# A change to a kernel

A Trainium2 kernel in Tile. Each change is traced through the code before it is run; then its result is given, and at the end why.

## The inputs

From the reference program:

~~~python
D_MODEL = 2048
BATCH = 1
SEQ = 256
DEPTH = 1
N_MEM = 256
MLSTM_WIDTH = D_MODEL // 2
MLSTM_HEADS = 4
MLSTM_HEAD_DIM = MLSTM_WIDTH // MLSTM_HEADS
MLSTM_CHUNK = 64
CONV_WIDTH = 4
ATTN_WIDTH = D_MODEL - MLSTM_WIDTH
ATTN_HEAD_DIM = 128
ATTN_HEADS = ATTN_WIDTH // ATTN_HEAD_DIM
DILATED_PATTERNS = ((128, 1), (512, 4), (2048, 16))
ATTN_BLOCK = 128
REL_BUCKETS = 32
REL_MAX_DISTANCE = 2048
XATTN_HEADS = 4
XATTN_HEAD_DIM = D_MODEL // XATTN_HEADS
FFN_HIDDEN = -(-8 * D_MODEL // (3 * 256)) * 256
DEEPNORM_ALPHA = (2 * DEPTH) ** 0.25
DEEPNORM_BETA = (8 * DEPTH) ** -0.25
LN_EPS = 1e-5
IN_SPLITS = (MLSTM_WIDTH, MLSTM_WIDTH, MLSTM_WIDTH, MLSTM_WIDTH, MLSTM_HEADS, MLSTM_HEADS,
             ATTN_WIDTH, ATTN_WIDTH, ATTN_WIDTH)
IN_WIDTH = sum(IN_SPLITS)
kernel_name = "hymba_mlstm_dilated_attn_deepnorm"
_drawn_inputs = setup_inputs
def setup_inputs(seed: int = 0) -> dict:
    key = jax.random.key(seed)
    ks = jax.random.split(key, 24)
    nrm = lambda k, shape, scale: jax.random.normal(k, shape, jnp.float32) * scale
    beta = DEEPNORM_BETA
    col_scales = (1.0, 1.0, beta, 1.0, 1.0, 1.0, 1.0, 1.0, beta)
    col_scale = jnp.concatenate([jnp.full((n,), s, jnp.float32) for n, s in zip(IN_SPLITS, col_scales)])
    x = nrm(ks[0], (BATCH, SEQ, D_MODEL), 1.0)
    mem = nrm(ks[1], (BATCH, N_MEM, D_MODEL), 1.0)
    w_in = nrm(ks[2], (DEPTH, D_MODEL, IN_WIDTH), D_MODEL ** -0.5) * col_scale
    forget_init = jnp.tile(jnp.linspace(3.0, 6.0, MLSTM_HEADS, dtype=jnp.float32)[None], (DEPTH, 1))
    gate_b = jnp.concatenate([nrm(ks[3], (DEPTH, MLSTM_HEADS), 0.1),
                              forget_init + nrm(ks[4], (DEPTH, MLSTM_HEADS), 0.1)], axis=-1)
    conv_w = nrm(ks[5], (DEPTH, CONV_WIDTH, 2 * MLSTM_WIDTH), CONV_WIDTH ** -0.5)
    conv_b = nrm(ks[6], (DEPTH, 2 * MLSTM_WIDTH), 0.02)
    mh_g = 1.0 + nrm(ks[7], (DEPTH, MLSTM_WIDTH), 0.02)
    rel_bias = nrm(ks[8], (REL_BUCKETS, ATTN_HEADS), 0.5)
    w_out = nrm(ks[9], (DEPTH, D_MODEL, D_MODEL), D_MODEL ** -0.5) * beta
    xq = nrm(ks[10], (DEPTH, D_MODEL, D_MODEL), D_MODEL ** -0.5)
    xk = nrm(ks[11], (DEPTH, D_MODEL, D_MODEL), D_MODEL ** -0.5)
    xv = nrm(ks[12], (DEPTH, D_MODEL, D_MODEL), D_MODEL ** -0.5) * beta
    xo = nrm(ks[13], (DEPTH, D_MODEL, D_MODEL), D_MODEL ** -0.5) * beta
    w1 = nrm(ks[14], (DEPTH, D_MODEL, FFN_HIDDEN), D_MODEL ** -0.5)
    w3 = nrm(ks[15], (DEPTH, D_MODEL, FFN_HIDDEN), D_MODEL ** -0.5)
    w2 = nrm(ks[16], (DEPTH, FFN_HIDDEN, D_MODEL), FFN_HIDDEN ** -0.5) * beta
    ln_g = 1.0 + nrm(ks[17], (DEPTH, 3, D_MODEL), 0.02)
    ln_b = nrm(ks[18], (DEPTH, 3, D_MODEL), 0.02)
    return {"x": x, "mem": mem, "w_in": w_in, "gate_b": gate_b, "conv_w": conv_w, "conv_b": conv_b,
            "mh_g": mh_g, "rel_bias": rel_bias, "w_out": w_out, "xq": xq, "xk": xk, "xv": xv,
            "xo": xo, "w1": w1, "w3": w3, "w2": w2, "ln_g": ln_g, "ln_b": ln_b}
def setup_inputs(seed=0):
    import zlib
    import numpy as np
    out = dict(_drawn_inputs(seed))
    spreads = {}
    factors = {'conv_b': 8.0, 'mh_g': 8.0, 'rel_bias': 3.089}
    for name, (base, spread) in spreads.items():
        noise = np.random.default_rng([zlib.crc32(name.encode()), seed]).standard_normal(out[name].shape)
        drawn = base * np.exp(spread * noise) if base else spread * noise
        out[name] = __import__('jax').numpy.asarray(drawn.astype(out[name].dtype))
    for name, factor in factors.items():
        out[name] = (out[name] * factor).astype(out[name].dtype)
    return out
~~~

## The kernel

This version passes the check below. Parts that the changes do not touch are left out, as marked.

~~~python
import math
from contextlib import ExitStack
import numpy as np
import concourse.bass as bass
import concourse.tile as tile
from concourse import mybir
from concourse._compat import with_exitstack
from concourse.masks import make_identity
F32 = mybir.dt.float32
F32R = mybir.dt.float32r
ACT = mybir.ActivationFunctionType
ALU = mybir.AluOpType
AX = mybir.AxisListType
PSUM = bass.MemoryType.PSUM
DRAM = bass.MemoryType.DRAM
P = 128
D = 2048
S = 256
KT = D // P
FFN = 5632
HT = FFN // P
MH, MD = 4, 256
AH, AD = 8, 128
XH, XD = 4, 512
BUCKETS = 32
MAX_DIST = 2048
ALPHA = 2.0 ** 0.25
EPS = 1e-5
NEG = -1.0e30
U = 2 * S - 1
W = 1024
NSLOT, RAW, SPLIT = 34, 3, 5
LAG, HEAD, POOLED, LAG2 = 6, 8, 5, 8
WARM = 2
SEVENS = (2, 4, 6, 8, 10, 13, 15, 17)
VALUES = (1, 4, 6)
MIXED = (2, 4, 6)
PLANS = {g: [0, 1, (2,), 3, (4,), 5, (6,), 7] for g in range(2, FFN // 256, 2)} | {2: [0, 1, (2,), 3, (4,), 5, 6, 7]}
PLAN_A = [0, 1, 3, (2,), (4,), 5, (6,), 7, (8,), (10,), 9, 11]
# ... lines 40 to 45 stand in the diff
QM, KM, VM, OM, GI, QA, KA, VA = 0, 1024, 2048, 3072, 4096, 4104, 5128, 6152
QK_GROUPS = [QA, KA, QA + 512, KA + 512, QM, KM, QM + 512, KM + 512]
V_GROUPS = [VA, VM, OM]
@with_exitstack
def decoder_layer(ctx: ExitStack, tc: tile.TileContext, A):
    nc = tc.nc
    V, SC, G, T = nc.vector, nc.scalar, nc.gpsimd, nc.tensor
    CONV = V
    const = ctx.enter_context(tc.tile_pool(name="const", bufs=1))
    up = ctx.enter_context(tc.tile_pool(name="up", bufs=1))
    wp = ctx.enter_context(tc.tile_pool(name="wp", bufs=SPLIT))
    small = ctx.enter_context(tc.tile_pool(name="small", bufs=4))
    pg = ctx.enter_context(tc.tile_pool(name="pg", bufs=5, space=PSUM))
    ps = ctx.enter_context(tc.tile_pool(name="ps", bufs=3, space=PSUM))
    dram = ctx.enter_context(tc.tile_pool(name="dram", bufs=1, space=DRAM))
    free_slots = list(range(NSLOT))
    free_halves = []
    held = {}
    def big(name, dt=F32R):
        i = free_slots.pop(0)
        t = up.tile([P, 1024], dt, tag=f"u{i}", name=name)
        held[id(t)] = (i, t)
        return t
    def slot(name):
        if len(free_halves) < 3 and free_slots:
            t = big(name, F32)
            i, _ = held.pop(id(t))
            pair = {"i": i, "free": 2}
            for c in range(2):
                free_halves.append((t[:, c * 512 : (c + 1) * 512], pair))
        t, pair = free_halves.pop(0)
# ... lines 77 to 79 left out
    def free(*tiles):
        for t in tiles:
            where, _ = held.pop(id(t))
            if isinstance(where, int):
                free_slots.append(where)
                continue
            where["free"] += 1
            if where["free"] == 2:
                free_halves[:] = [x for x in free_halves if x[1] is not where]
                free_slots.append(where["i"])
            else:
                free_halves.append((t, where))
    def bank(name):
        return pg.tile([P, 512], F32, tag="g", name=name)
    def sbank(name):
        return ps.tile([P, 512], F32, tag="s", name=name)
    def as_f32(t):
        return t.bitcast(F32)
    latest = {}
    def split(hi, lo, src):
        SC.copy(hi, src)
        latest["lo"] = V.tensor_tensor(out=lo, in0=src, in1=as_f32(hi), op=ALU.subtract).ins
    def upper_part(hi, lo, src):
        SC.copy(hi, src)
        return lambda: V.tensor_tensor(out=lo, in0=src, in1=as_f32(hi), op=ALU.subtract)
    def split_rows(src, name):
        t = big(name)
        split(t[:, :512], t[:, 512:], src)
        return t
    class Operand:
        def __init__(self, name):
            self.name, self.parts, self.mixed = name, {}, {}
        def views(self, j):
            if j not in self.parts:
                self.parts[j] = big(f"{self.name}{j}")
            v = self.parts[j].rearrange("p (s x t) -> p s x t", s=2, x=2)
            return v[:, :, 0], v[:, :, 1]
        def put(self, j, src):
            split(*self.views(j), src.rearrange("p (s t) -> p s t", s=2))
        def mix(self, j, src):
            d = slot(f"{self.name}d{j}")
            a11, a21, a12, a22 = (src[:, i * P : (i + 1) * P] for i in range(4))
            s1, s3, s2, s4 = (d[:, i * P : (i + 1) * P] for i in range(4))
            V.tensor_tensor(out=s1, in0=a21, in1=a22, op=ALU.subtract)
# ... lines 124 to 128 left out
        def mix_again(self, j):
            r = slot(f"{self.name}r{j}")
            hi, lo = (as_f32(v) for v in self.views(j))
            V.tensor_tensor(out=r.rearrange("p (s t) -> p s t", s=2), in0=hi, in1=lo, op=ALU.add)
            self.mix(j, r)
            free(r)
# ... lines 135 to 141 left out
        def free(self, j):
            free(self.parts.pop(j))
            if j in self.mixed:
                free(self.mixed.pop(j))
        def get(self, kt, x, a=0, n=S):
            at = (kt % 2) * 512 + x * S + a
            return self.parts[kt // 2][:, at : at + n]
# ... lines 149 to 158 left out
    def fetch(src, name):
        def get(b):
            w = wp.tile([P, 2, W], F32, tag="w", name=f"{name}w{b}", bufs=RAW)
            nc.sync.dma_start(out=w, in_=src[b])
            return w
        return get
    def fetch_pair(src, name):
        def get(b):
            w = wp.tile([P, 2, W], F32, tag="w", name=f"{name}w{b}", bufs=RAW)
            for c in range(2):
                nc.sync.dma_start(
                    out=w[:, :, c * 512 : (c + 1) * 512],
                    in_=src[c][b // 2][:, b % 2].rearrange("p (s c) -> p s c", s=2),
                )
            return w
        return get
    def plain(get, b, name, kept=()):
# ... lines 176 to 186 left out
    def weights(src, n, name, load=None):
# ... lines 188 to 223 left out
        banks = token_banks(name)
# ... lines 225 to 238 left out
        V.tensor_tensor(out=t2[:, :512], in0=t[:, :512], in1=q[:, 3], op=ALU.add)
        V.tensor_tensor(out=t2[:, 512:], in0=t2[:, :512], in1=q[:, 2], op=ALU.add)
        for to, x, n in (("P1", w[:, 0], 1), (("P2", "P3"), w[:, 1], 2), (("P5", "P7"), t, 2), (("Q6", "Q4"), t2, 2)):
# ... lines 242 to 248 left out
    def gemm_seven(op, get, nkt, name, plan, early, order=None, kept=range(0), last=False, leave=False, between=None):
        order = order or list(range(nkt))
        of = {i: bank(f"{name}{i}") for i in ("P2", "P3", "Q4", "E", "P1")}
        of |= {i: sbank(f"{name}{i}") for i in ("P5", "P7", "Q6")}
        banks = [[of["P2"], of["P3"]], [of["Q4"], of["E"]]]
# ... lines 254 to 259 left out
        def tile_products(m, n, wh, wl, cols=range(2)):
# ... lines 261 to 268 left out
        behind = []
# ... lines 270 to 292 left out
        def rest():
            for c in range(2):
                for n, wh, wl in behind:
                    yield tile_products(1, n, wh, wl, (c,))
            for n, wh, wl in behind:
                free(wh, wl)
                if last and n % 2:
                    op.free(order[n] // 2)
        if leave:
            return banks, rest()
        for _ in rest():
            pass
        return banks
    class Stream:
        def __init__(self, ahead):
            self.ahead, self.tiles, self.work = ahead, [], {}
        def tile(self, prepare, first, second=None):
            self.tiles.append((prepare, first, second))
            return len(self.tiles) - 1
        def at(self, t, place, f, *args):
            self.work.setdefault((t, place), []).append((f, args))
        def run(self):
            waiting = iter(self.tiles)
            def upper():
                tile = next(waiting, None)
                return tile[0]() if tile else lambda: None
            def do(t, place):
                for f, args in self.work.pop((t, place), ()):
                    f(*args)
            for _ in range(self.ahead):
                upper()()
            for t, (_, first, second) in enumerate(self.tiles):
# ... lines 325 to 334 left out
            for t, place in sorted(self.work):
                do(t, place)
    class Group:
        turns = 0
        def __init__(self, stream, op, get, name, plan, order=None, last=False, kept=()):
            self.op, self.get, self.name, self.last, self.kept, self.behind = op, get, name, last, kept, []
            self.order = order or list(range(2 * len(plan)))
            self.begun, self.w, self.of = set(), {}, None
            self.final = [b for b in plan if isinstance(b, int)][-1]
            self.final7 = [b for b in plan if not isinstance(b, int)][-1][0]
            self.begin = len(stream.tiles)
            for step in plan:
                (self.plain if isinstance(step, int) else self.seven)(stream, step)
            self.end = len(stream.tiles) - 1
        def banks(self):
            return [[self.of[i] for i in pair] for pair in (("P2", "P3"), ("Q4", "E"))]
        def product(self, to, lhsT, rhs, end):
            if self.of is None:
                names = ("P2", "P3", "Q4", "E", "P1")
                n = Group.turns % 5
                Group.turns += 1
                self.of = {i: bank(f"{self.name}{i}") for i in names[n:] + names[:n]}
                self.of |= {i: sbank(f"{self.name}{i}") for i in ("P5", "P7", "Q6")}
            T.matmul(self.of[to], lhsT, rhs, start=to not in self.begun, stop=end)
            self.begun.add(to)
        def plain(self, stream, b):
            for i in range(2):
                n, parts = 2 * b + i, []
                def prepare(i=i, n=n, parts=parts):
                    if i == 0:
                        self.w[b] = self.get(b)
                    if n in self.kept:
                        parts += [big(f"{self.name}{x}{n}") for x in "hl"]
                    else:
                        parts += [wp.tile([P, W], F32R, tag=f"w{x}", name=f"{self.name}{x}{n}") for x in "hl"]
                    return upper_part(*parts, self.w[b][:, i])
                def products(m, cols=range(2), n=n, parts=parts):
                    wh, wl = parts
                    xh, xl = (self.op.get(self.order[n], x, m * P, P) for x in (0, 1))
                    to = (("P2", "P3"), ("Q4", "E"))[m]
                    for c in cols:
                        cs = slice(c * 512, (c + 1) * 512)
                        self.product(to[c], xh, wh[:, cs], False)
# ... lines 378 to 383 stand in the diff
                    stream.tile(prepare, lambda p=products: p(0))
                    self.behind.append(lambda c, p=products: p(1, (c,)))
                else:
                    stream.tile(prepare, lambda p=products: p(0), lambda p=products: p(1))
        def seven(self, stream, step):
            (b,) = step
            j, s = self.order[2 * b] // 2, {}
            def into(parts, x, n=2):
                parts += [wp.tile([P, W], F32R, tag=f"w{i}", name=f"{self.name}{i}{b}") for i in "hl"]
                return upper_part(*(p[:, : 512 * n] for p in parts), x[:, : 512 * n])
            def one(parts):
                s["w"], s["t"] = self.get(b), big(f"{self.name}t{b}", F32)
                s["q"] = s["w"].rearrange("p i (c n) -> p (i c) n", c=2)
# ... lines 397 to 401 left out
            def two(parts):
                s["t2"] = big(f"{self.name}s{b}", F32)
                V.tensor_tensor(out=s["t2"][:, :512], in0=s["t"][:, :512], in1=s["q"][:, 3], op=ALU.add)
                return into(parts, s["w"][:, 1])
            def three(parts):
# ... lines 407 to 412 left out
            for prepare, to in ((one, ("P1",)), (two, ("P2", "P3")), (three, ("P5", "P7")), (four, ("Q6", "Q4"))):
                parts = []
                def products(to=to, parts=parts):
                    wh, wl = parts
                    for i, k in enumerate(to):
                        cs = slice(i * 512, (i + 1) * 512)
# ... lines 419 to 422 left out
                    if self.last and "Q4" in to:
                        self.op.free(j)
                t = stream.tile(lambda f=prepare, p=parts: f(p), products)
            if b == self.final7:
                self.first7 = t
    class FeatureGroup:
        def __init__(self, stream, op, src, name, load=None, last=False):
            self.name, self.rows, self.banks, self.t = name, [], [], {}
            self.op, self.src, self.load, self.last, self.w = op, src, load, last, {}
            self.begin = len(stream.tiles)
            for n in range(KT // 2):
# ... lines 434 to 437 left out
            self.end = len(stream.tiles) - 1
            for j in range(2):
                for c in range(2):
                    stream.at(self.end, 2, self.evacuate, j, c)
# ... lines 442 to 449 left out
        def products(self, n, parts):
# ... lines 451 to 453 left out
            order = [(f, s) for f in range(4) for s in range(2)]
            if n == 0:
                order.sort(key=lambda x: x[1])
            for f, s in order:
                kt, cs = 2 * n + s, slice(s * 512 + f * P, s * 512 + (f + 1) * P)
                end, b = kt == KT - 1, self.banks[f]
                T.matmul(b, wh[:, cs], self.op.both(kt), start=kt == 0, stop=end, skip_group_check=True)
                T.matmul(b[:, :S], wl[:, cs], self.op.get(kt, 0), start=False, stop=end, skip_group_check=True)
# ... lines 462 to 472 left out
    def gemm_features(op, src, name, load=None, last=False):
        banks = [bank(f"{name}b{f}") for f in range(4)]
        for n, wh, wl in weights(src, KT // 2, name, load):
            order = [(f, s) for f in range(4) for s in range(2)]
            if n == 0:
                order.sort(key=lambda x: x[1])
            for f, s in order:
                kt, cs = 2 * n + s, slice(s * 512 + f * P, s * 512 + (f + 1) * P)
                end = kt == KT - 1
# ... lines 482 to 488 left out
    def features(banks, name):
# ... lines 490 to 499 left out
    def turned(rows, j, name):
        pt = sbank(name)
        for s in range(2):
            for m in range(2):
                at = (2 * j + s) * P
                T.transpose(pt[:, s * S + m * P : s * S + (m + 1) * P], rows[m][:, at : at + P], ident)
        return pt
    ident = const.tile([P, P], F32, tag="ident", name="ident")
# ... lines 508 to 515 left out
    for _ in range(WARM):
# ... lines 517 to 522 left out
    def bias_table():
# ... lines 524 to 535 left out
        rows = dram.tile([P, AH * U], F32, tag="rows", name="rows")
# ... lines 537 to 551 left out
    yT = Operand("yT")
    class Head:
        def __init__(self, h, operands, pair):
            self.h, self.operands, self.pair = h, operands, pair
        def scores(self):
            q, k, self.v = self.operands()
            sc = self.sc = sbank(f"sc{self.h}")
            T.matmul(sc[:, :256], q[:, P:], k, start=True, stop=True)
            T.matmul(sc[:, 256:384], q[:, :P], k[:, :P], start=True, stop=True)
        def exponents(self):
# ... lines 562 to 566 left out
            st = self.st = small.tile([P, 6], F32, tag="ast", name=f"ast{self.h}")
# ... lines 568 to 573 left out
        def weigh(self):
            e, st = self.e, self.st
            V.reciprocal(st[:, 4:6], st[:, 2:4])
            for i, cs in enumerate((slice(0, 256), slice(256, 384))):
                V.tensor_scalar(
                    out=e[:, cs], in0=e[:, cs], scalar1=st[:, 4 + i : 5 + i], scalar2=None, op0=ALU.mult
                )
        def turn(self):
            e, pt = self.e, sbank(f"pt{self.h}")
            T.transpose(pt[:, 0:128], e[:, 256:384], ident)
            T.transpose(pt[:, 128:256], e[:, 0:128], ident)
            T.transpose(pt[:, 256:384], e[:, 128:256], ident)
            pT = self.pT = slot(f"apT{self.h}")
            SC.copy(pT[:, :384], pt[:, :384])
            free(e)
        def values(self):
            s, pT, v = self.h % 2, self.pT, self.v
            if s == 0:
                self.pair["po"] = sbank(f"po{self.h}")
            o = self.pair["po"][:, s * S : (s + 1) * S]
            T.matmul(o, v[0], pT[:, :256], start=True, stop=False)
            T.matmul(o[:, P:], v[1], pT[:, 256:384], start=False, stop=True)
            free(pT)
        def take(self):
            if self.h % 2:
                yT.put(4 + self.h // 2, self.pair["po"])
        def place(self, t):
            for dt, where, f in (
                (0, 0, self.scores), (0, 3, self.exponents), (1, 4, self.weigh), (3, 0, self.turn),
                (4, 0, self.values), (4, 4, self.take),
            ):
                mix.at(t + dt, where, f)
# ... lines 606 to 653 left out
            cols = self.cols = const.tile([P, 4, MH], F32, tag="cols", name="cols")
# ... lines 655 to 670 left out
        def place(self, t):
            for dt, where, f in (
                (0, 0, self.products), (1, 3, self.logs), (2, 4, self.shift), (4, 3, self.maxima),
                (6, 0, self.columns),
            ):
                mix.at(t + dt, where, f)
            for h in range(MH):
                mix.at(t + 8 + h, 3, self.exponents, h)
    class Convolved:
        def __init__(self, raw, ft, name):
            self.raw, self.ft, self.name = raw, ft, name
# ... lines 682 to 702 left out
        def place(self, t):
            mix.at(t, 4, self.half, 0)
            mix.at(t + 1, 4, self.half, 1)
            mix.at(t + 2, 3, self.tanh)
            mix.at(t + 2, 4, self.gate)
    class Memory:
        def __init__(self, h, q, k):
            self.h, self.q, self.k = h, q, k
# ... lines 711 to 720 left out
        def weigh(self):
            w, e = slot(f"mw{self.h}"), gates.es[self.h]
            V.scalar_tensor_tensor(
                out=w[:, :384], in0=self.sc[:, :384], scalar=MD ** -0.5 / 4.0, in1=e[:, :384],
                op0=ALU.mult, op1=ALU.mult,
            )
            free(e)
            self.w = w
        def values(self):
            h, w = self.h, self.w
            hb, dn = self.hb, self.dn = sbank(f"mh{h}"), sbank(f"md{h}")
            vh = [vm[r][h // 2][:, h % 2 * MD : (h % 2 + 1) * MD] for r in range(2)]
            steps = ((0, 0, 0), (1, 0, S), (1, 1, P))
            for n, (m, r, at) in enumerate(steps):
                for o, x in ((hb[:, m * MD : (m + 1) * MD], vh[r]), (dn[:, m : m + 1], ones)):
                    T.matmul(o, w[:, at : at + P], x, start=n == 0, stop=n != 1, skip_group_check=True)
            free(w)
# ... lines 738 to 764 left out
        def turn(self):
            pt = self.pt = sbank(f"mpt{self.h}")
# ... lines 767 to 773 left out
        def take(self):
            yT.put(self.h, self.pt)
        def place(self, t):
            for dt, where, f in (
                (0, 0, self.scores), (0, 4, self.weigh), (2, 0, self.values), (2, 4, self.norm),
                (3, 3, self.scale), (5, 0, self.turn), (5, 4, self.take),
            ):
                mix.at(t + dt, where, f)
# ... lines 782 to 790 left out
    def add(m, g, banks, scale=ALPHA, cols=range(2)):
        for c in cols:
            t = z[m][2 * g + c]
            V.scalar_tensor_tensor(out=t, in0=t, scalar=scale, in1=banks[m][c], op0=ALU.mult, op1=ALU.add)
    def into_z(g, scale):
# ... lines 796 to 809 left out
    def into_rows(rows, name):
# ... lines 811 to 822 left out
    def whole(rows, banks):
        for m in range(2):
            for c in range(2):
                V.tensor_tensor(out=rows[m][c], in0=rows[m][c], in1=banks[m][c], op=ALU.add)
    class Norm:
        def __init__(self, i, name):
            self.name = name
            self.g, self.b = load_row(A["ln_g"][i], name + "g"), load_row(A["ln_b"][i], name + "b")
            self.st = [small.tile([P, 4, 6], F32, tag=f"lst{m}", name=f"{name}st{m}", bufs=2) for m in range(2)]
        def add(self, m, g, banks, stats=True, scale=ALPHA):
            add(m, g, banks, scale)
            if stats:
                for c in (2 * g, 2 * g + 1):
                    self.stats(m, c)
        def stats(self, m, c):
            V.bn_stats(out=self.st[m][:, c], in_=z[m][c])
        def scales(self, m):
            mv = small.tile([P, 2], F32, tag="lmv", name=f"{self.name}mv{m}")
            V.bn_aggr(out=mv, in_=self.st[m].rearrange("p a b -> p (a b)"))
            r = small.tile([P, 2], F32, tag="lr", name=f"{self.name}r{m}")
            V.tensor_scalar(out=r[:, 0:1], in0=mv[:, 1:2], scalar1=EPS, scalar2=None, op0=ALU.add)
            G.tensor_tensor(out=r[:, 1:2], in0=r[:, 0:1], in1=mhalf, op=ALU.pow)
            return mv[:, 0:1], r[:, 1:2]
        def finish(self, m, stats=False):
# ... lines 847 to 849 left out
            mean, scale = self.scales(m)
# ... lines 851 to 861 left out
        def rest(self):
# ... lines 863 to 870 left out
        def end(self):
            free(*self.g, *self.b)
    def turn(m, t, name):
        pt = sbank(name)
        for i in range(4):
            T.transpose(pt[:, i * P : (i + 1) * P], t[:, i * P : (i + 1) * P], ident)
        return pt
    def scaled(pt, j0, cols, name):
        y = slot(name)
        for i in range(4):
            kt = 2 * j0 + i
            SC.activation(
                y[:, i * P : (i + 1) * P], pt[:, i * P : (i + 1) * P], ACT.Identity,
                scale=cols[:, 0, kt : kt + 1], bias=cols[:, 1, kt : kt + 1],
            )
        return y
    def parts_of(op, j0, m, y):
        for j in range(2):
            hi, lo = (x[:, :, m * P : (m + 1) * P] for x in op.views(j0 + j))
# ... lines 890 to 907 left out
    V.tensor_tensor(out=gw2[:, :, 32:40], in0=gw, in1=as_f32(gw2[:, :, :8]), op=ALU.subtract)
    for j in MIXED_X:
        xT.mix_again(j)
    mix, gates = Stream(4), Gates()
    def rows_group(i, plan, rows):
        group = Group(mix, xT, fetch(A["w_v"][i], f"v{i}"), f"v{i}", plan)
        def whole(m, c):
            r = rows[m][c]
            V.tensor_tensor(out=r, in0=r, in1=group.banks()[m][c], op=ALU.add)
        mix.at(group.first7 + EARLY, 4, lambda: into_rows(rows, f"v{i}r")(group.of))
        for m in range(2):
            for c in range(2):
                mix.at(group.end, 1 + m, whole, m, c)
        return group
    def features_group(i, last=False):
        return FeatureGroup(mix, xT, A["w_qk"][i], f"i{i}", last=last)
    def convolve(group, first, x, *starts):
        out = []
        for j, t in enumerate(starts):
            c = Convolved(lambda j=j: group.rows[j], first + 2 * j, f"{x}{j}")
            c.place(t)
            out.append(c)
        return out
    def heads(h0, qk, c, starts):
        for h, t in zip(range(h0, h0 + 4), starts):
# ... lines 933 to 938 left out
            Head(h, operands, pair).place(t)
            if h % 2:
                mix.at(t + 1, 2, lambda j=h % 4 // 2: free(*qk(j)))
# ... lines 942 to 944 left out
    heads(0, lambda j: (qk0[j], qk0[2 + j]), 0, [i2.begin + ATT + 4 * h for h in range(4)])
    gates.place(i2.begin + GATES)
    i4, i5 = features_group(4), features_group(5)
    heads(4, lambda j: (i2.rows[j], i3.rows[j]), 1, [i4.begin + ATT + 4 * h for h in range(4)])
    q0 = convolve(i4, 0, "q", i5.begin + 1, i5.begin + 4)
    v1 = rows_group(1, PLAN_V[1], vm)
    mix.at(i5.end + ATT + 2, 2, lambda: free(*va[0], *va[1]))
    v2 = rows_group(2, PLAN_V[2], gate)
    def load_gates():
        for c in range(2):
            t = slot(f"mg{c}")
            mg.append(t)
            nc.sync.dma_start(out=t, in_=A["mh_g"][c : c + 1, :].to_broadcast([P, 512]))
    def halve_gates():
        for t in mg:
            V.tensor_scalar(out=t, in0=t, scalar1=0.5, scalar2=None, op0=ALU.mult)
    def gated(m, c):
        t = gate[m][c]
        SC.activation(t, t, ACT.Tanh, scale=0.5)
        V.scalar_tensor_tensor(out=t, in0=t, scalar=1.0, in1=mg[c], op0=ALU.add, op1=ALU.mult)
    mix.at(v1.end, 3, load_gates)
    mix.at(v2.begin + 3, 3, halve_gates)
    i6, i7 = features_group(6), features_group(7, last=True)
    for c in range(2):
        for m in range(2):
            mix.at(i6.begin + c, 4, gated, m, c)
    mix.at(i6.begin + 2, 4, lambda: free(*mg))
    k0 = convolve(i5, 8, "k", v1.begin + 1, i6.begin + 1)
    for h in range(2):
        Memory(h, q0[h], k0[h]).place(i6.begin + MEM + 6 * h)
    memT, kx = Operand("mT"), Operand("kx")
    mem_raw = {}
    def fetch_mem(j):
        mem_raw[j] = slot(f"mTraw{j}")
        nc.sync.dma_start(out=mem_raw[j], in_=A["memT"][j])
    def load_mem(j):
        if j in mem_raw:
            memT.put(j, mem_raw[j])
            free(mem_raw.pop(j))
    for j in range(KT // 2):
        mix.at(i7.begin + MEMT + j, 0, fetch_mem, j)
    def keys_group(g):
        group = FeatureGroup(mix, memT, A["xk"][g], f"xk{g}", load_mem)
        def take(j):
            kx.put(2 * g + j, group.rows[j])
            free(group.rows[j])
        for j in range(2):
            mix.at(group.end + 1 + j, 4, take, j)
        return group
    xk0, xk1 = keys_group(0), keys_group(1)
    q1 = convolve(i6, 4, "q", i7.begin + 1, i7.begin + 4)
    k1 = convolve(i7, 12, "k", xk0.begin + 1, xk0.begin + 4)
    for h in range(2):
        Memory(2 + h, q1[h], k1[h]).place(xk0.begin + MEM2 + 5 * h)
    lt, lrow, lp = const.tile([P, 2, KT], F32, tag="lt", name="lt"), [], []
    def load_norm():
        lrow.append(slot("lrow"))
        for i, x in enumerate(("ln_g", "ln_b")):
            nc.sync.dma_start(
                out=lrow[0][:KT, i * P : (i + 1) * P], in_=A[x][1].rearrange("c (i p) -> (c i) p", p=P)
            )
    def turn_norm():
        lp = sbank("ltp")
        for i in range(2):
            T.transpose(lp[:, i * KT : (i + 1) * KT], lrow[0][:KT, i * P : (i + 1) * P], ident[:KT, :KT])
        V.tensor_copy(lt.rearrange("p a k -> p (a k)"), lp[:, : 2 * KT])
        free(lrow[0])
# ... lines 1012 to 1134 stand in the diff
        if n % 2 == 0:
            w0[n // 2] = f0(n // 2)
        if n < POOLED:
            wh, wl = (wp.tile([P, W], F32R, tag=f"w{x}", name=f"f0{x}{n}") for x in "hl")
        else:
            wh, wl = big(f"f0h{n}"), big(f"f0l{n}")
        SC.copy(wh, w0[n // 2][:, n % 2])
        return wh, wl
    def lower(n):
        wh, wl = head[n]
        V.tensor_tensor(out=wl, in0=w0[n // 2][:, n % 2], in1=as_f32(wh), op=ALU.subtract)
    def normal(m, c):
        y = scaled(turns.pop((m, c)), 2 * c, lt, f"x2y{m}{c}")
        p = list(parts_of(x2, 2 * c, m, y))
        for hi, _, v in p:
            SC.copy(hi, v)
        ys[m, c] = y, p
    def normal_low(m, c):
        y, p = ys.pop((m, c))
        for hi, lo, v in p:
            V.tensor_tensor(out=lo, in0=v, in1=as_f32(hi), op=ALU.subtract)
# ... lines 1156 to 1162 stand in the diff
        for n in ns:
            token_products(x2, banks0, m, n, *head[n], False)
    head, turns, ys = {}, {}, {}
    with tc.manual_schedule(engines={mybir.EngineType.PE, mybir.EngineType.DVE, mybir.EngineType.Activation}):
        for n in range(POOLED):
            head[n] = upper(n)
        for n in range(2):
            lower(n)
        step(6)
        for c in range(2):
            add(0, 1, banks, 1.0, (c,))
            ln.stats(0, 2 + c)
        r0 = ln.scales(0)
        add(1, 1, banks, 1.0, (0,))
        ln.stats(1, 2)
        ln.bare(0, r0)
        lower(2)
        step(3)
        for c in range(3):
            turn_in(0, c)
# ... lines 1183 to 1188 left out
        ln.stats(1, 3)
        r1 = ln.scales(1)
        normal_low(0, 1)
        lower(3)
        ln.bare(1, r1)
# ... lines 1194 to 1196 left out
        turn_in(0, 3)
# ... lines 1198 to 1200 left out
        turn_in(1, 0)
# ... lines 1202 to 1206 left out
        turn_in(1, 1)
# ... lines 1208 to 1215 left out
        turn_in(1, 2)
# ... lines 1217 to 1219 left out
        turn_in(1, 3)
# ... lines 1221 to 1225 left out
    hT = Operand("hT")
# ... lines 1227 to 1229 left out
    class Hidden:
        def __init__(self, j, parts, name, rows=None):
            self.j, self.parts, self.name, self.rows, self.hs, self.pt = j, parts, name, rows, {}, {}
        def gated(self, i, m):
            h = self.hs[i, m] = slot(f"{self.name}h{i}{m}")
            g, u = self.parts(m, i)
            SC.activation(h[:, :256], g, ACT.Silu)
            V.tensor_tensor(out=h[:, :256], in0=h[:, :256], in1=u, op=ALU.mult)
            if self.rows:
                free(self.rows[m][i])
        def turn(self, i):
            pt = self.pt[i] = sbank(f"{self.name}p{i}")
# ... lines 1242 to 1248 left out
        def take(self, i):
            j, pt = self.j + i, self.pt.pop(i)
            if j in SEVENS:
                h = self.hs[i] = slot(f"{self.name}t{i}")
                SC.copy(h, pt)
                hT.put(j, h)
            else:
                hT.put(j, pt)
        def mix(self, i):
# ... lines 1258 to 1267 left out
    def hidden_group(g):
        plan = PLANS[g]
        rows, name = [], f"f{g}"
        group = Group(ffn, x2, fetch_pair(A["w13"][g - 2 : g], name), name, plan, last=g == n - 2)
        def whole(m, c):
            r = rows[m][c]
            V.tensor_tensor(out=r, in0=r, in1=group.banks()[m][c], op=ALU.add)
# ... lines 1275 to 1281 left out
    def second_group(c, name, get, plan, order, scale, norm=None, last=False):
        group = Group(ffn, hT, get, name, plan, order, last)
# ... lines 1284 to 1290 left out
        parts = []
# ... lines 1292 to 1302 left out
    rest = ln.rest()
# ... lines 1304 to 1311 left out
    order = list(range(2 * half, HT))
    nkt = len(order)
    norm = {}
    def start_norm():
        norm["l2"] = Norm(2, "l2")
# ... lines 1317 to 1320 left out
    kept = range(nkt - LAG2, nkt)
# ... lines 1322 to 1325 left out
    with tc.manual_schedule(engines={mybir.EngineType.PE, mybir.EngineType.DVE, mybir.EngineType.Activation}):
        ffn.run()
        ln, banks = norm["l2"], final.banks()
# ... lines 1329 to 1338 left out
def _bucket(dist):
    exact = BUCKETS // 2
    d = np.maximum(dist, 1).astype(np.float32)
    big = exact + (
# ... lines 1343 to 1366 left out
def _layout(i):
    w_in = i["w_in"][0]
    wo, w1, w3 = i["w_out"][0], i["w1"][0], i["w3"][0]
    order = list(range(8, 16)) + list(range(8))
    wo = wo.reshape(KT, P, D)[order].reshape(D, D)
# ... lines 1372 to 1399 left out
def kernel(**inputs):
# ... lines 1401 to 1407 left out
    A = {
        k[3:]: nc.dram_tensor(k, a.shape, mybir.dt.from_np(a.dtype), kind="ExternalInput").ap()
# ... lines 1410 to 1416 left out
~~~

## The check

Each version is built for the chip and then run in the instruction-level simulator with its race detector on. The run must end, and the outputs must be finite and agree with the reference within bounds. A version can fail by a data race, a semaphore race, a deadlock, NaN or inf, wrong values, a read of memory that it has not written, or a refusal by the build. The simulator fills memory that was never written with NaN and refuses most reads of bytes that still belong to an earlier tile. Tile gives a tile its slot at its first write; tiles of one tag take their slots in the order in which the code first writes them, while other ready work may be reordered; a deadlock over slots is found when the kernel is built. The race detector takes semaphore waits and drains, with what follows from them, as order. Queue order serves between TensorE's matmuls and transposes, except in the row-tile case below; on another engine it does not order a compute instruction's write after an earlier compute instruction's read, whatever the distance. It also counts as data races, when nothing orders them, two engines on one PSUM bank and 32-partition quadrant, reads included; two matmuls from different row tiles of one tiling mode into one bank and quadrant; and two Pool instructions in which different Q7 cores both read or both write the same 16 partitions, the cores being counted from each operand's start partition. A wait on an engine's compute instruction covers its earlier compute instructions. Most reads of SBUF or PSUM bytes last written under another tensor's name are refused, padding included.

## Change 1, to the kernel above

~~~diff
--- before.py
+++ after.py
@@ -40,6 +40,16 @@
 MIXED_X = (2, 4, 6)
 PLAN_V = [[0, 1, (2,), 3, (4,), 5, (6,), 7]] * 3
 ATT, GATES, MEM, MEM2, MEMT = 0, 1, 4, 7, -2
+MIXED_Y, PLAN_WO = (5, 7, 1), [0, 2, (1,), (3,), 4, (5,), 6, 7]
+MIXED_O, PLAN_XO = (1, 3, 5), ([0, 2, (1,), 4, (3,), (5,), 6, 7], [0, (1,), 2, (3,), 4, 5, 6, 7])
+PLAN_XV = ([0, 2, (1,), 3, (4,), 5, (6,), 7], [(1,), 0, (4,), 2, (6,), 3, 5, 7])
+MIX_Y, MIX_M, MIX_O, LN0, X1 = (1, 3, 5), (1, 9, 13), (0, 2, 10), 0, 1
+CROSS = (
+    (1, 4), (2, 4), (4, 0), (4, 3), (4, 4), (5, 4), (6, 4), (7, 0), (7, 4), (9, 0), (9, 4), (10, 0), (10, 4)
+)
+CROSS_LAST = (
+    (0, 4), (0, 4), (2, 0), (2, 3), (1, 4), (3, 3), (3, 4), (4, 0), (4, 4), (6, 0), (6, 4), (7, 0), (7, 4)
+)
 EARLY, GATED, TURN, MIX = 0, 1, 3, 5
 REST = (0, 0, 0, 0, 1, 1, 2, 2, 3, 3, 4, 4, 5, 14, 15, 20, 21)
 MIXING = (0, 0, 22)
@@ -378,6 +388,8 @@
                         self.product(to[c], xh, wl[:, cs], False)
                     for c in cols:
                         self.product(to[c], xl, wh[:, c * 512 : (c + 1) * 512], n == 2 * self.final + 1)
+                    if m and 1 in cols and n in self.kept:
+                        free(*parts)
                     if m and n % 2 and self.last and 1 in cols:
                         self.op.free(self.order[n] // 2)
                 if n in self.kept:
@@ -1012,123 +1024,179 @@
     mix.at(xk0.begin, 3, load_norm)
     mix.at(xk0.begin + 3, 0, turn_norm)
     mix.at(xk1.end, 3, lambda: free(*vm[0], *vm[1], *gate[0], *gate[1]))
-    with tc.manual_schedule(engines={mybir.EngineType.PE, mybir.EngineType.DVE, mybir.EngineType.Activation}):
-        mix.run()
-    free_slots.append(NSLOT)
-    def keys(g):
-        for j, r in enumerate(features(gemm_features(memT, A["xk"][g], f"xk{g}", load_mem), f"xk{g}")):
-            kx.put(2 * g + j, r)
-            free(r)
-    z = [[slot(f"z{m}{c}") for c in range(4)] for m in range(2)]
+    mix.at(xk1.begin, 4, free_slots.append, NSLOT)
+    z, norms = [[None] * 4 for _ in range(2)], {}
+    def load_z():
+        for m in range(2):
+            for c in range(4):
+                if c % 2 == 0:
+                    t = big(f"z{m}{c}", F32)
+                z[m][c] = t[:, c % 2 * 512 : (c % 2 + 1) * 512]
+                nc.sync.dma_start(out=z[m][c], in_=A["x"][m, c])
+    def start_norm(i):
+        norms[i] = Norm(i, f"l{i}")
+    def into_sum(group, g, scale):
+        mix.at(group.first7 + EARLY, 4, lambda: into_z(g, scale)(group.of))
+        if not group.kept:
+            for m in range(2):
+                for c in range(2):
+                    mix.at(group.end, 1 + m, lambda m=m, c=c: add(m, g, group.banks(), 1.0, (c,)))
+    order = list(range(8, 16)) + list(range(8))
+    wo = [
+        Group(mix, yT, fetch(A["w_out"][g], f"wo{g}"), f"wo{g}", PLAN_WO, order, last=g == 1) for g in range(2)
+    ]
+    for g in range(2):
+        into_sum(wo[g], g, ALPHA)
+    for t, j in zip(MIX_Y, MIXED_Y):
+        mix.at(xk1.begin + t, 4, yT.mix_again, j)
+    mix.at(xk1.end, 3, load_z)
+    mix.at(wo[1].begin, 3, start_norm, 0)
+    xk2, xk3 = keys_group(2), keys_group(3)
+    means = {}
+    def scales(m):
+        means[m] = norms[0].scales(m)
+    def centre(m, c):
+        t = z[m][c]
+        V.scalar_tensor_tensor(
+            out=t, in0=t, scalar=means[m][0], in1=norms[0].g[c], op0=ALU.subtract, op1=ALU.mult
+        )
+    def widen(m, c):
+        t = z[m][c]
+        V.scalar_tensor_tensor(
+            out=t, in0=t, scalar=means[m][1], in1=norms[0].b[c], op0=ALU.mult, op1=ALU.add
+        )
+    steps = [(lambda m=m, c=c: norms[0].stats(m, c)) for m in range(2) for c in range(4)]
     for m in range(2):
-        for c in range(4):
-            nc.sync.dma_start(out=z[m][c], in_=A["x"][m, c])
-    order = list(range(8, 16)) + list(range(8))
-    ln = Norm(0, "l0")
-    for j in (5, 7):
-        yT.mix_again(j)
-    for g in range(2):
-        get, plan = fetch(A["w_out"][g], f"wo{g}"), [0, 2, (1,), 4, 5, (3,), 6, 7]
-        banks = gemm_seven(yT, get, KT, f"wo{g}", plan, into_z(g, ALPHA), order, last=g == 1)
+        steps.append(lambda m=m: scales(m))
+    for m in range(2):
+        for f in (centre, widen):
+            steps += [(lambda f=f, m=m, c=c: f(m, c)) for c in range(4)]
+    steps.append(lambda: norms[0].end())
+    for i, f in enumerate(steps):
+        mix.at(xk2.begin + LN0 + i // 2, 4, f)
+    vx, x1 = [[None] * 4 for _ in range(2)], Operand("x1")
+    def values(g, plan):
+        rows = []
+        group = Group(mix, memT, fetch(A["xv"][g], f"xv{g}"), f"xv{g}", plan, last=g == 1)
+        mix.at(group.first7 + EARLY, 4, lambda: into_rows(rows, f"xv{g}r")(group.of))
+        def whole(m, c):
+            r = vx[m][2 * g + c] = rows[m][c]
+            V.tensor_tensor(out=r, in0=r, in1=group.banks()[m][c], op=ALU.add)
         for m in range(2):
-            ln.add(m, g, banks, stats=False, scale=1.0)
-    keys(2)
-    keys(3)
-    for m in range(2):
-        ln.finish(m, stats=True)
-    ln.end()
-    vx, x1 = [[None] * 4 for _ in range(2)], Operand("x1")
-    to_mix = list(VALUES)
-    def mix_next():
-        if to_mix:
-            with tc.issue_after(latest["lo"]):
-                memT.mix_again(to_mix.pop(0))
-    def values(g, plan, between=None):
-        rows = []
-        get = fetch(A["xv"][g], f"xv{g}")
-        banks = gemm_seven(memT, get, KT, f"xv{g}", plan, into_rows(rows, f"xv{g}r"), last=g == 1, between=between)
-        whole(rows, banks)
-        for m in range(2):
-            vx[m][2 * g : 2 * g + 2] = rows[m]
-    def turn_in():
-        while len(x1.parts) < KT // 2 and 2 * len(memT.parts) + len(x1.parts) <= 10:
-            j = len(x1.parts)
-            x1.put(j, turned([z[m][j // 2] for m in range(2)], j % 2, f"x1p{j}"))
-    one, two, three = VALUES
-    values(0, [0, 2, (one,), 3, (two,), 5, (three,), 7], mix_next)
-    values(1, [(one,), 0, (two,), 2, (three,), 3, 5, 7], turn_in)
+            for c in range(2):
+                mix.at(group.end, 1 + m, whole, m, c)
+        return group
+    xv = [values(g, PLAN_XV[g]) for g in range(2)]
+    for t, j in zip(MIX_M, VALUES):
+        mix.at(xk3.begin + t, 4, memT.mix_again, j)
+    pts = {}
+    def turn_x1(j):
+        pts[j] = turned([z[m][j // 2] for m in range(2)], j % 2, f"x1p{j}")
+    def put_x1(j):
+        x1.put(j, pts.pop(j))
+    for j in range(KT // 2):
+        mix.at(xv[1].first7 + X1 + j, 0, turn_x1, j)
+        mix.at(xv[1].first7 + X1 + j, 4, put_x1, j)
     oT, qx = Operand("oT"), Operand("qx")
     scale = XD ** -0.5
-    def cross(h):
-        sc = sbank(f"xs{h}")
-        for i in range(2):
-            o = sc[:, i * S : (i + 1) * S]
-            for n in range(4):
-                kt = 4 * h + n
-                qh, ql = (qx.get(kt, lo, i * P, P) for lo in (0, 1))
-                kh, kl = kx.get(kt, 0), kx.get(kt, 1)
-                T.matmul(o, qh, kh, start=n == 0, stop=False)
-                T.matmul(o, qh, kl, start=False, stop=False)
-                T.matmul(o, ql, kh, start=False, stop=n == 3)
-        st = small.tile([P, 6], F32, tag="xst", name=f"xst{h}")
-        V.tensor_reduce(
-            out=st[:, 0:2], in_=sc.rearrange("p (i m) -> p i m", i=2), axis=AX.X, op=ALU.max, negate=True
-        )
-        V.tensor_scalar(out=st[:, 0:2], in0=st[:, 0:2], scalar1=scale, scalar2=None, op0=ALU.mult)
-        e_t = slot(f"xe{h}")
-        e = e_t.rearrange("p (i m) -> p i m", i=2)
-        for i in range(2):
-            SC.activation(
-                e[:, i], sc[:, i * S : (i + 1) * S], ACT.Exp, bias=st[:, i : i + 1], scale=scale,
-                accum_out=st[:, 2 + i : 3 + i],
+    class Cross:
+        def __init__(self, h, group):
+            self.h, self.group, self.v, self.po = h, group, [], {}
+        def query(self, j):
+            r = self.group.rows[j]
+            qx.put(2 * self.h + j, r)
+            free(r)
+        def scores(self):
+            h = self.h
+            sc = self.sc = sbank(f"xs{h}")
+            for i in range(2):
+                o = sc[:, i * S : (i + 1) * S]
+                for n in range(4):
+                    kt = 4 * h + n
+                    qh, ql = (qx.get(kt, lo, i * P, P) for lo in (0, 1))
+                    kh, kl = kx.get(kt, 0), kx.get(kt, 1)
+                    T.matmul(o, qh, kh, start=n == 0, stop=False)
+                    T.matmul(o, qh, kl, start=False, stop=False)
+                    T.matmul(o, ql, kh, start=False, stop=n == 3)
+            for j in range(2):
+                qx.free(2 * h + j)
+                kx.free(2 * h + j)
+        def exponents(self):
+            sc, st = self.sc, small.tile([P, 6], F32, tag="xst", name=f"xst{self.h}")
+            self.st, self.e = st, slot(f"xe{self.h}")
+            V.tensor_reduce(
+                out=st[:, 0:2], in_=sc.rearrange("p (i m) -> p i m", i=2), axis=AX.X, op=ALU.max, negate=True
             )
-        V.reciprocal(st[:, 4:6], st[:, 2:4])
-        for i in range(2):
-            V.tensor_scalar(
-                out=e[:, i], in0=e[:, i], scalar1=st[:, 4 + i : 5 + i], scalar2=None, op0=ALU.mult
-            )
-        pt = sbank(f"xp{h}")
-        for m in range(2):
+            V.tensor_scalar(out=st[:, 0:2], in0=st[:, 0:2], scalar1=scale, scalar2=None, op0=ALU.mult)
             for i in range(2):
-                T.transpose(
-                    pt[:, m * S + i * P : m * S + (i + 1) * P], e[:, i, m * P : (m + 1) * P], ident
+                SC.activation(
+                    self.e[:, i * S : (i + 1) * S], sc[:, i * S : (i + 1) * S], ACT.Exp, bias=st[:, i : i + 1],
+                    scale=scale, accum_out=st[:, 2 + i : 3 + i],
                 )
-        pT = split_rows(pt, f"xpT{h}")
-        free(e_t)
-        v = [split_rows(vx[m][h], f"vx{m}{h}") for m in range(2)]
-        free(vx[0][h], vx[1][h])
-        for j in range(2):
-            qx.free(2 * h + j)
-            kx.free(2 * h + j)
-        for j in range(2):
-            po = sbank(f"xo{h}{j}")
+        def weigh(self):
+            st = self.st
+            V.reciprocal(st[:, 4:6], st[:, 2:4])
+            for i in range(2):
+                e = self.e[:, i * S : (i + 1) * S]
+                V.tensor_scalar(out=e, in0=e, scalar1=st[:, 4 + i : 5 + i], scalar2=None, op0=ALU.mult)
+        def value(self, m):
+            self.v.append(split_rows(vx[m][self.h], f"vx{m}{self.h}"))
+            free(vx[m][self.h])
+        def turn(self):
+            pt = self.pt = sbank(f"xp{self.h}")
+            for m in range(2):
+                for i in range(2):
+                    T.transpose(
+                        pt[:, m * S + i * P : m * S + (i + 1) * P],
+                        self.e[:, i * S + m * P : i * S + (m + 1) * P], ident,
+                    )
+            free(self.e)
+        def weights(self):
+            self.pT = split_rows(self.pt, f"xpT{self.h}")
+        def values(self, j):
+            po = self.po[j] = sbank(f"xo{self.h}{j}")
             for s in range(2):
                 o = po[:, s * S : (s + 1) * S]
                 ds = slice((2 * j + s) * P, (2 * j + s + 1) * P)
                 for m in range(2):
-                    vh, vl = (v[m][:, x * 512 : (x + 1) * 512][:, ds] for x in (0, 1))
-                    a, b = (pT[:, x * 512 + m * S : x * 512 + (m + 1) * S] for x in (0, 1))
+                    vh, vl = (self.v[m][:, x * 512 : (x + 1) * 512][:, ds] for x in (0, 1))
+                    a, b = (self.pT[:, x * 512 + m * S : x * 512 + (m + 1) * S] for x in (0, 1))
                     T.matmul(o, vh, a, start=m == 0, stop=False)
                     T.matmul(o, vh, b, start=False, stop=False)
                     T.matmul(o, vl, a, start=False, stop=m == 1)
-            oT.put(2 * h + j, po)
-        free(pT, *v)
+            if j:
+                free(self.pT, *self.v)
+        def take(self, j):
+            oT.put(2 * self.h + j, self.po[j])
+        def place(self, t, steps):
+            for (dt, where), f in zip(
+                steps,
+                (
+                    lambda: self.query(0), lambda: self.query(1), self.scores, self.exponents, lambda: self.value(0),
+                    self.weigh, lambda: self.value(1), self.turn, self.weights, lambda: self.values(0),
+                    lambda: self.take(0), lambda: self.values(1), lambda: self.take(1),
+                ),
+            ):
+                mix.at(t + dt, where, f)
+    xq = [FeatureGroup(mix, x1, A["xq"][h], f"xq{h}", last=h == XH - 1) for h in range(XH)]
     for h in range(XH):
-        for j, r in enumerate(features(gemm_features(x1, A["xq"][h], f"xq{h}", last=h == XH - 1), f"xq{h}")):
-            qx.put(2 * h + j, r)
-            free(r)
-        cross(h)
-    ln = Norm(1, "l1")
-    for j in (1, 3):
-        oT.mix_again(j)
-    plan = [0, 2, (1,), 4, (3,), 5, 6, 7]
-    banks = gemm_seven(oT, fetch(A["xo"][0], "xo0"), KT, "xo0", plan, into_z(0, ALPHA))
-    for m in range(2):
-        ln.add(m, 0, banks, scale=1.0)
-    plan, kept = [0, (1,), 2, (3,), 4, 5, 6, 7], range(KT - LAG, KT)
-    banks, behind = gemm_seven(
-        oT, fetch(A["xo"][1], "xo1"), KT, "xo1", plan, into_z(1, ALPHA), None, kept, True, leave=True
-    )
+        Cross(h, xq[h]).place(xq[h].end, CROSS if h < XH - 1 else CROSS_LAST)
+    xo = [
+        Group(
+            mix, oT, fetch(A["xo"][g], f"xo{g}"), f"xo{g}", PLAN_XO[g], last=g == 1,
+            kept=range(KT - LAG, KT) if g else (),
+        )
+        for g in range(2)
+    ]
+    for g in range(2):
+        into_sum(xo[g], g, ALPHA)
+    for t, j in zip(MIX_O, MIXED_O):
+        mix.at(xq[3].begin + t, 4, oT.mix_again, j)
+    mix.at(xq[3].begin, 3, start_norm, 1)
+    with tc.manual_schedule(engines={mybir.EngineType.PE, mybir.EngineType.DVE, mybir.EngineType.Activation}):
+        mix.run()
+    ln, banks = norms[1], xo[1].banks()
+    behind = iter([(lambda f=f, c=c: f(c)) for c in range(2) for f in xo[1].behind])
     x2 = Operand("x2")
     f0, w0 = fetch(A["w13_tokens"], "f0"), {}
     def upper(n):
@@ -1156,7 +1224,7 @@
         free(y)
     def step(n=1):
         for _ in range(n):
-            next(behind, None)
+            next(behind, lambda: None)()
     def turn_in(m, c):
         turns[m, c] = turn(m, z[m][c], f"x2p{m}{c}")
     def head_products(m, *ns):
~~~

### Trace

1. Hunks in order.
- Constants: `PLAN_WO`, `PLAN_XO`, `PLAN_XV`, the mix times, and the `CROSS` and `CROSS_LAST` step tables.
- `Group.plain.products`: kept weights (tiles of pool `up`) are freed after the m=1, column 1 products.
- The large hunk: `mix.run()` moves later. The w_out, xk2, xk3, xv, xq, cross-attention and xo stages become stream items. `z` becomes halves of `big` tiles. Norm 0 becomes a list of scheduled steps. Norm 1 is created by `start_norm(1)`. `behind` becomes an iterator of callables.
- `step`: it calls what the iterator gives.

2. Kept weights. For xo1, `kept=range(KT - LAG, KT)` = range(10, 16), so blocks 5, 6 and 7 give six `behind` entries. The new iterator runs c=0 for all six, then c=1 for all six. Is any weight freed before its last use? `free(*parts)` needs `m and 1 in cols`. The m=0 call `p(0)` has m=0, the m=1 call with `(0,)` lacks column 1, and the call with `(1,)` is the last one. This closes on `if m and 1 in cols and n in self.kept`. The last ffn group goes through the same free; whether its omitted tail frees the parts a second time is in lines left out.

3. Stepping. `step(6)` makes six c=0 calls, so `banks[1][0]` is complete when `add(1, 1, banks, 1.0, (0,))` reads it. `banks[0][c]` was completed by the stream's `p(0)` calls. After twelve calls, `next(behind, lambda: None)()` is harmless. No fault here.

4. yT mixing and order. The order is 8..15, 0..7. Block (1,) gives order[2]//2 = 5, (3,) gives order[6]//2 = 7, and (5,) gives order[10]//2 = 1, which matches `MIXED_Y`. yT1 is made by Memory 1, placed at i6.begin+10, with `take` at +15, before xk1.begin+5. yT3 comes from Memory 3, placed at xk0.begin+12, with its take at +17. That is xk1.begin+9, about two tiles into wo0. Its block 7 is the last of `PLAN_WO`, after twenty-two tiles. Order holds.

5. Norm 0. Does centring wait for every sum? The adds of wo1 sit at wo1.end, places 1 and 2, and xk2.begin is wo1.end+1. `steps` has 8 stats, 2 scales, 16 centre/widen and 1 end, so 27 entries, at offsets 0 to 13. `steps = [(lambda m=m, c=c: norms[0].stats(m, c)) ...]` covers m=0,1 and c=0..3, so all four columns of `st[m]` are written before `norms[0].scales(m)`. `norms[0]` itself is made at wo[1].begin, place 3. Late binding is avoided by the default arguments. Norm 0 is complete.

6. Values. memT 1, 4 and 6 are mixed at xk3.begin+1, +9 and +13. The last is xv0.begin+5, while block (6,) of `PLAN_XV[0]` follows 2+2+4+2+4+2 = 16 tiles. It comes in time. x1 is turned from `z` from xv[1].first7+1 onward, long after the 14 offsets of step 5.

7. Cross attention. oT1, oT3 and oT5 are the j=1 takes of heads 0, 1 and 2, each at xq[h].end+10, place 4. xq3.begin is xq2.end+1, and `MIX_O` puts the mix of oT5 at xq3.begin+10 = xq2.end+11. oT3 is mixed at xq3.begin+2 = xq1.end+11. oT1 is mixed at xq3.begin, which is xq0.end+17. All are after their takes. Head 3 uses `CROSS_LAST`, with takes at xq3.end+6 and +7. xo0 starts at xq3.end+1 and reaches blocks 6 and 7 after 2+2+4+2+4+4 = 18 tiles. `query(1)` at offset 0, place 4 needs `group.rows[1]`, whose creation is in lines left out.

8. Slots of `up`. One slot is added by `free_slots.append` at xk1.begin instead of after the old `mix.run()`. The peak cannot be formed from the printed lines.

9. Norm 1. What replaces the removed lines? The old code had `ln.add(m, 0, banks, scale=1.0)` for m=0,1, with the default `stats=True`. It therefore ran `self.stats(m, c)` for c in (0, 1). The new xo0 goes through `into_sum`, whose callback is `add(m, g, group.banks(), 1.0, (c,))`. That is the free function `add`, which only does `V.scalar_tensor_tensor` on `z[m][2 * g + c]`. It holds no `bn_stats`.

10. Who else writes `st[0][:, 0]` and `st[0][:, 1]` of norm "l1"? `Norm.__init__` only allocates `small.tile([P, 4, 6], ...)`. `start_norm(1)` only constructs the object. `steps` names `norms[0]` alone. `into_z` served the old version too, beside the old stats, and gets no norm argument. After `mix.run()`, the printed unbroken lines are the `upper` and `lower` calls, `step(6)`, then `add(0, 1, banks, 1.0, (c,))` with `ln.stats(0, 2 + c)` for c=0,1, then `r0 = ln.scales(0)`. Only columns 2 and 3 of row block 0 are filled.

11. The read. `scales(0)` runs `V.bn_aggr(out=mv, in_=self.st[m].rearrange("p a b -> p (a b)"))`, so it takes all 24 floats per partition. Twelve of them (columns 0 and 1, 48 bytes per partition) have no writer under this tile. Tag `lst0` has `bufs=2`. Norm 0 took one slot, and the first write of "l1st0" takes the other, which no earlier norm used. Those bytes were never written at all and hold the NaN fill. For m=1, columns 0 and 1 are likewise unwritten on the printed lines; `ln.stats(1, 2)` and `ln.stats(1, 3)` are the ones seen, and other lines between are left out. The m=0 case is already decided.

12. Could a race come first? In `turn` of Cross, `free(self.e)` is Python bookkeeping, and Tile adds the waits for a reused slot. PSUM tiles are whole banks taken by tag. No unordered pair shows in the printed lines.

13. Weighing. The missing statistics for norm 1 are certain on every schedule: half of the `bn_aggr` input is never-written SBUF. A build failure over slots or a late `rows` entry is only possible, and nothing printed supports it. The forecast is a read of unwritten memory at `ln.scales(0)`. If that read were let through, the same bytes would show up as NaN in mean and variance, so NaN is the second-ranked form of the one fault.

Verdict before the run: it reads memory that it has not written, or goes out of bounds (chance of passing: 4 in 100).

### Result

The version read memory that it had not written, or went out of bounds.

~~~text
RuntimeError: Attempt to read data for sbuf tensor l1st0_6129 (id: 894) accessed memory that's partially uninitialized
~~~

## Trying a fix

Steps 9 to 11 found it: `l1st0_6129` (id 894) is norm 1's statistics tile for m=0, whose columns 0 and 1 lost their writer; `l1st1` likely has the same gap. Four scheduled `norms[1].stats` calls after the adds of `xo[0]` restore both.

~~~diff
--- before.py
+++ after.py
@@ -1194,4 +1194,7 @@
         mix.at(xq[3].begin + t, 4, oT.mix_again, j)
     mix.at(xq[3].begin, 3, start_norm, 1)
+    for m in range(2):
+        for c in range(2):
+            mix.at(xo[0].end + 1, 4, lambda m=m, c=c: norms[1].stats(m, c))
     with tc.manual_schedule(engines={mybir.EngineType.PE, mybir.EngineType.DVE, mybir.EngineType.Activation}):
         mix.run()
~~~

The adds at `xo[0].end`, places 1 and 2, finish columns 0 and 1 of both row blocks before the four calls one tile later. Norm 1 exists since `xq[3].begin`, and the later lines fill columns 2 and 3. No tile or slot is added. The build already finished, so slot accounting held. What remains is a wrong value or a race past `bn_aggr` that the stopped run hid. A pass is likely. Chance of passing: 86 in 100.

The patched version passed the check.

The run confirms that the restored statistics close the fault and that nothing hidden behind it fails the check; the patched version was not run on a chip. The patch cures the fault and gives up no part of the change. The two calls for m=1 were not tested apart from those for m=0. That `l1st1` had the same gap rests partly on left-out lines, as the "likely" in the cause allows.

## Why change 1 failed

The deciding rule, that memory must be written before it is read, comes from the check and the message. Before the change, the default `stats=True` of `Norm.add` protected these lines, because the call `ln.add(m, 0, banks, scale=1.0)` after `xo0` also took the statistics of columns 0 and 1. A chip would be harmed too (not run): by the code, mean and variance would take in whatever those bytes held.

The trace in hindsight. The forecast was right. Steps 9 to 11 decided it. Step 4 is false where it puts block 7 of `PLAN_WO` "after twenty-two tiles"; the steps before it take 2+2+4+4+2+4+2 = 20, and the order still holds. The step 2 doubt about a second free in the last ffn group, the `rows` entry in step 7 and the slot peak in step 8 rested on left-out lines. The result shows that the failing version built and got as far as this read, so none of them stopped the build, and the patched version then passed. Step 11 left row block 1 partly open; the patched version writes its columns 0 and 1 as well.

To carry over. When a change replaces a method such as `ln.add` by another function, list every side effect of the method, here the `bn_stats` hidden behind a default argument, and find who now writes each part of a tile that a later instruction, here `bn_aggr`, reads.
